# A change to a kernel

A Trainium2 kernel in Tile for eight cores. Each change is traced through the code before it is run; then its result is given, and at the end why.

## The inputs

From the reference program:

~~~python
D_MODEL = 1024
BATCH = 1
SEQ = 4096
DEPTH = 1
CHUNK = 64
N_META = 16
D_MIX = D_MODEL
CONV_WIDTH = 4
LRU_WIDTH = D_MIX // 2
LRU_BLOCKS = 8
LRU_BLOCK = LRU_WIDTH // LRU_BLOCKS
LRU_C = 8.0
DN_HEADS = 4
DN_HEAD_DIM = (D_MIX - LRU_WIDTH) // DN_HEADS
DN_WIDTH = DN_HEADS * DN_HEAD_DIM
N_GROUPS = 4
EXPERTS_PER_GROUP = 8
N_EXPERTS = N_GROUPS * EXPERTS_PER_GROUP
TOP_K = 2
D_EXPERT = D_MODEL // 4
MOE_BLOCK = 256
EPS = 1e-6
PROJ_WIDTH = 2 * LRU_WIDTH + 4 * DN_WIDTH + 2 * DN_HEADS
kernel_name = 'hymba_rglru_gdn_hier_moe_block'
~~~

The reference program's inputs, by name, type and shape, before any split over the cores:

~~~text
x: bfloat16 [1, 4096, 1024]
meta_tokens: bfloat16 [16, 1024]
mix_norm: bfloat16 [1, 1024]
w_in: bfloat16 [1, 1024, 3080]
lru_conv_w: bfloat16 [1, 4, 512]
lru_conv_b: bfloat16 [1, 512]
lru_w_r: bfloat16 [1, 8, 64, 64]
lru_b_r: bfloat16 [1, 512]
lru_w_i: bfloat16 [1, 8, 64, 64]
lru_b_i: bfloat16 [1, 512]
lru_lambda: bfloat16 [1, 512]
lru_out_norm: bfloat16 [1, 512]
dn_conv_w: bfloat16 [1, 4, 1536]
dn_a_log: bfloat16 [1, 4]
dn_dt_bias: bfloat16 [1, 4]
dn_out_norm: bfloat16 [1, 128]
w_out: bfloat16 [1, 1024, 1024]
ffn_norm: bfloat16 [1, 1024]
router_group_w: bfloat16 [1, 1024, 4]
router_group_b: bfloat16 [1, 4]
router_expert_w: bfloat16 [1, 1024, 32]
router_expert_b: bfloat16 [1, 32]
moe_w_gate: bfloat16 [1, 32, 1024, 256]
moe_w_up: bfloat16 [1, 32, 1024, 256]
moe_w_down: bfloat16 [1, 32, 256, 1024]
final_norm: bfloat16 [1024]
~~~

## The kernel

This version passes the check below. Parts that the changes do not touch are left out, as marked.

~~~python
import math
import concourse.bass as bass
from concourse import mybir
from concourse.replica_groups import get_cc_xor_peer_info
F32 = mybir.dt.float32
F32R = mybir.dt.float32r
F16 = mybir.dt.float16
BF16 = mybir.dt.bfloat16
I32 = mybir.dt.int32
ACT = mybir.ActivationFunctionType
OP = mybir.AluOpType
AX = mybir.AxisListType
RG = [list(range(8))]
P = 128
D = 1024
PRE = 16
NT = 512
T0 = PRE + NT
# ... lines 19 to 25 left out
class Mixer:
    def __init__(self, tc, ins, const, keep):
        self.tc, self.nc, self.ins = tc, tc.nc, ins
        self.const, self.keep = const, keep
# ... lines 30 to 121 left out
    def vector_rows(self, sp):
        nc, ins = self.nc, self.ins
# ... lines 124 to 127 left out
        for n, k in (("mix_norm", 8), ("lru_conv_b", 4), ("lru_b_r", 4), ("lru_b_i", 4), ("lru_lambda", 4), ("lru_out_norm", 4), ("dn_out_norm", 1), ("ffn_norm", 8), ("lru_conv_w", 16), ("dn_conv_w", 48)):
            src = ins[n][0, :, :].rearrange("w (k p) -> (w k) p", p=P) if n.endswith("conv_w") else ins[n][0, :].rearrange("(k p) -> k p", p=P)
# ... lines 130 to 143 left out
    def load_group(self, c0):
        t = self.rp.tile([P, 8, 256], F32R, name=f"wg{c0}", tag="wg", bufs=3)
        self.nc.gpsimd.dma_start(out=t[:], in_=self.ins["w_in"][0, :, c0 : c0 + 256].rearrange("(k p) c -> p k c", p=P))
# ... lines 147 to 153 left out
    def phase1(self):
        tc, nc, ins = self.tc, self.nc, self.ins
        pid = self.pid
        keep = self.keep
# ... lines 158 to 162 left out
        tp0 = tpc.__enter__()
        al = tp0.tile([P, 2], BF16, name="al")
        rs0 = tp0.tile([P, 2], F32, name="rs0")
        with tc.sbuf_pool(name="p1i", bufs=1, reuse_waits="tile") as ip, tc.psum_pool(name="p1ip", bufs=2, reuse_waits="tile") as pp, tc.psum_pool(name="p1iq", bufs=1, reuse_waits="tile") as pq:
            xpm = ip.tile([PRE, D], BF16, name="xpm")
            nc.sync.dma_start(out=xpm[:], in_=ins["meta_tokens"][:, :])
            xpx = ip.tile([PRE, D], BF16, name="xpx")
            nc.sync.dma_start(out=xpx[:], in_=ins["x"][0, bass.ds(((pid + 7) % 8) * NT + (NT - PRE), PRE), :])
            xm = ip.tile([P, NC, D], BF16, name="xm")
            for q in range(2):
                nc.sync.dma_start(out=xm[:, 2 * q : 2 * q + 2, :], in_=ins["x"][0, bass.ds(pid * NT + 2 * q * P, 2 * P), :].rearrange("(j p) f -> p j f", p=P))
            wba_b = ip.tile([P, 8, 8], BF16, name="wbab")
            nc.sync.dma_start(out=wba_b[:], in_=ins["w_in"][0, :, 3072:3080].rearrange("(k p) c -> p k c", p=P))
            self.vector_rows(ip)
            V.memset(al[:], 0.0)
            for o in (32, 96):
                nc.sync.dma_start(out=al[o : o + 4, 0:1], in_=ins["dn_a_log"][0:1, :].rearrange("a b -> b a"))
                nc.sync.dma_start(out=al[o : o + 4, 1:2], in_=ins["dn_dt_bias"][0:1, :].rearrange("a b -> b a"))
# ... lines 181 to 187 left out
            xp = ip.tile([PRE, D], BF16, name="xp")
# ... lines 189 to 192 left out
            junk = ip.tile([P, D], BF16, name="junk")
            junk2 = ip.tile([P, D], BF16, name="junk2")
# ... lines 195 to 202 left out
            S.activation(rs[:], ss[:], ACT.Sqrt, bias=self.cvals["eps"], scale=1.0 / D)
# ... lines 204 to 213 left out
            S.copy(out=rsb[:, PRE:], in_=psr[:, 0, :])
            S.copy(out=rsb[:, :PRE], in_=psr[:, 1, :PRE])
# ... lines 216 to 223 left out
        with tc.sbuf_pool(name="p1t", bufs=3, reuse_waits="tile") as tp, tc.psum_pool(name="p1p", bufs=3, reuse_waits="tile") as pp, tc.psum_pool(name="p1q", bufs=1, reuse_waits="tile") as pq:
# ... lines 225 to 239 left out
            def tile(x):
                name, h = seq[x]
                taps = [self.v("dn_conv_w", w * 12 + cols[name][1] + h, True) for w in range(4)]
                raw = raws[x % 3]
                S.copy(out=h2(raw[:, 3:]), in_=pss.pop(x))
                dg = tp.tile([P, 2, P], F32R, name="dgc", tag="dgc")
                for w in range(2):
                    G.tensor_scalar(out=dg[:, w, :], in0=self.idf[:], scalar1=taps[2 + w], scalar2=None, op0=OP.mult)
                if x + 1 < 12:
                    front(x + 1)
                pc = pp.tile([P, 2, 512], F32, name="pcv", tag="pj")
                for w in range(2):
                    for hf in range(2):
                        TE.matmul(pc[:, hf, :HT], lhsT=dg[:, w, :], rhs=raw[:, 2 + w + hf * HT : 2 + w + hf * HT + HT], start=w == 0, stop=w == 1)
                rf = raw[:].bitcast(F32)
                y = tp.tile([P, T0], F32, name="cy", tag="cy", bufs=2)
                V.scalar_tensor_tensor(out=h2(y[:]), in0=h2(rf[:, 1 : 1 + T0]), scalar=taps[1], in1=pc[:, :, :HT], op0=OP.mult, op1=OP.add)
                V.scalar_tensor_tensor(out=y[:], in0=rf[:, 0:T0], scalar=taps[0], in1=y[:], op0=OP.mult, op1=OP.add)
                o = self.qkv.tile([P, T0], F32R, name=f"{name}{h}")
                outs[name].append(o)
                t = tp.tile([P, T0], F32, name="th", tag="t3")
                S.activation(t[:], y[:], ACT.Tanh)
                if name == "v":
                    V.scalar_tensor_tensor(out=o[:], in0=t[:], scalar=1.0, in1=y[:], op0=OP.add, op1=OP.mult)
                else:
                    V.scalar_tensor_tensor(out=o[:].bitcast(F32), in0=t[:], scalar=1.0, in1=y[:], op0=OP.add, op1=OP.mult)
                    sq = sqs[x] = tp.tile([P, T0], F32R, name="sq", tag="t4")
                    S.activation(sq[:], o[:].bitcast(F32), ACT.Square)
            def sums(x):
                sq = sqs.pop(x)
                for hf in range(2):
                    TE.matmul(psn[:, hf, :HT], lhsT=self.selN[:, x, :], rhs=sq[:, hf * HT : (hf + 1) * HT], start=x == 0, stop=x == 7)
# ... lines 272 to 303 left out
            def rows3(alf, lam, sa, sb, sbt):
# ... lines 305 to 309 left out
                G.tensor_scalar(out=cl[:, 2], in0=cl[:, 0], scalar1=0.5 * NT, scalar2=None, op0=OP.mult)
# ... lines 311 to 339 left out
        tpc.__exit__(None, None, None)
        self.lgroups = [self.load_group(0), self.load_group(256), self.load_group(2560)]
    def lru_setup(self):
        nc, ins = self.nc, self.ins
# ... lines 344 to 346 left out
        for m, n in enumerate(("lru_w_r", "lru_w_i")):
            for par in range(2):
                nc.sync.dma_start(out=wrs[64 * par : 64 * par + 64, m, :, :], in_=ins[n][0, :, :, :].rearrange("(t q) c d -> q c t d", q=2)[par])
        for par in range(2):
            nc.gpsimd.tensor_copy(out=wrr[64 * par : 64 * par + 64, :, :, 64 * par : 64 * par + 64], in_=wrs[64 * par : 64 * par + 64, :, :, :])
    def lru_start(self, tp, keep):
        V = self.nc.vector
        self.ltp = tp
        self.lsum = tp.tile([P, 2, NC], F32, name="lsum")
        self.lpay = keep.tile([P, 3, NC], F32, name="lpay")
        self.lru_a, self.lru_b, self.gl, self.zs, self.xcs = [], [], [], [], {}
        self.lraws = [tp.tile([P, 3 + T0], F32R, name=f"lraw{i}") for i in range(2)]
        for r in self.lraws:
            V.memset(r[:, 0:3].bitcast(F32), 0.0)
        self.groups = [self.lgroups[0], self.lgroups[1], self.lgroups[2], None, None, None]
    def lru_front(self, pp, ring, i):
        nc, tp = self.nc, self.ltp
        V, S, G, TE = nc.vector, nc.scalar, nc.gpsimd, nc.tensor
        wg = self.groups[i // 2]
        ldt = tp.tile([P, 3, P], F32R, name="ldt", tag="ldt", bufs=2)
        for w in range(3):
            V.tensor_scalar(out=ldt[:, w, :], in0=self.idf[:], scalar1=self.v("lru_conv_w", w * 4 + i), scalar2=None, op0=OP.mult)
        ps = self.proj(pp, ring, lambda k: wg[:, k, (i % 2) * P : (i % 2 + 1) * P])
        raw = self.lraws[i % 2]
        S.copy(out=h2(raw[:, 3:]), in_=ps)
        y = tp.tile([P, T0], F32, name="cy", tag="cy")
        S.activation(h2(y[:]), ps, ACT.Identity, scale=self.v("lru_conv_w", 12 + i), bias=self.v("lru_conv_b", i))
        pc = pp.tile([P, 2, 512], F32, name="pcv", tag="pj", bufs=ring)
        for w in range(3):
            for hf in range(2):
                TE.matmul(pc[:, hf, :HT], lhsT=ldt[:, w, :], rhs=raw[:, w + hf * HT : w + hf * HT + HT], start=w == 0, stop=w == 2)
        xc = self.xcs[i] = tp.tile([P, T0], F32, name="xc", tag="xc", bufs=2)
        V.tensor_tensor(out=h2(xc[:]), in0=h2(y[:]), in1=pc[:, :, :HT], op=OP.add)
        if i == 1:
            self.groups[3] = self.load_group(2816)
        if i == 3:
            self.groups[4] = self.load_group(512)
    def lru_back(self, pp, ring, i, op):
        nc, tp = self.nc, self.ltp
# ... lines 386 to 417 left out
    def zgate(self, pp, ring, i):
        nc, tp = self.nc, self.ltp
# ... lines 420 to 422 left out
        o = self.dn.tile([P, NT], F32R, name=f"zs{i}")
# ... lines 424 to 432 left out
    def lru(self, pp, mid, step, chunks):
# ... lines 434 to 437 left out
        def decay(i):
            t = self.dn.tile([P, NT], F32, name=f"ac{i}")
            V.tensor_tensor_scan(out=t[:], data0=self.lru_a[i][:, PRE:], data1=self.cvals["zero"].to_broadcast([P, NT]), initial=1.0, op0=OP.mult, op1=OP.add)
# ... lines 441 to 444 left out
        self.lru_front(pp, 3, 2)
# ... lines 446 to 449 left out
        self.lru_front(pp, 3, 3)
# ... lines 451 to 465 left out
        lv = self.lv = self.ltp.tile([P, NC], F32, name="lv")
        V.tensor_tensor(out=lv[:], in0=lsum[:, 0], in1=lsum[:, 1], op=OP.subtract)
        V.tensor_tensor(out=lv[:], in0=lv[:], in1=cl[:, 1], op=OP.mult)
        V.tensor_tensor(out=lv[:], in0=lv[:], in1=cl[:, 2], op=OP.add)
        S.activation(pay[:, 0], lv[:], ACT.Exp)
# ... lines 471 to 479 left out
    def gates(self, pp):
        tc, nc = self.tc, self.nc
        V, S, G = nc.vector, nc.scalar, nc.gpsimd
        for i in range(NC):
# ... lines 484 to 486 left out
            of = o[:, :NT].bitcast(F32)
# ... lines 488 to 492 left out
        S.activation(self.lv[:], self.cvals["one"].to_broadcast([P, NC]), ACT.Ln)
    def phase2(self):
        tc, nc = self.tc, self.nc
        V, S, G, TE = nc.vector, nc.scalar, nc.gpsimd, nc.tensor
        keep = self.keep
# ... lines 498 to 500 left out
        sp = spc.__enter__()
        ppc = tc.psum_pool(name="p2p", bufs=2, reuse_waits="tile")
        pp = ppc.__enter__()
        if True:
# ... lines 505 to 531 left out
            tv = tvc.__enter__()
# ... lines 533 to 536 left out
            for h in range(NH):
# ... lines 538 to 542 left out
                qds.append(d2.tile([P, NT], F32R, name=f"qd{h}"))
# ... lines 544 to 546 left out
            for h in range(NH):
# ... lines 548 to 559 left out
                pqk = pp.tile([P, NC, P], F32, name="pqk", tag="b")
                for i in range(NC):
                    sl = slice(PRE + i * P, PRE + (i + 1) * P)
                    TE.matmul(pk[:, i, :], lhsT=k[:, sl], rhs=k[:, sl], start=True, stop=True)
                    TE.matmul(pqk[:, i, :], lhsT=k[:, sl], rhs=q[:, sl], start=True, stop=True)
                V.tensor_tensor(out=QKD[h][:], in0=pqk[:], in1=DT, op=OP.mult)
                pb = pp.tile([P, NC, P], F32, name="pb2", tag="a", bufs=3)
                TE.matmul(fl(pb), lhsT=self.selB[:, h, :], rhs=rwr[:, PRE:], start=True, stop=True)
                V.tensor_tensor(out=DT, in0=DT, in1=pb[:], op=OP.mult)
                V.tensor_tensor(out=L[:], in0=pk[:], in1=DT, op=OP.mult)
                V.tensor_tensor(out=U[:], in0=L[:], in1=mask(0), op=OP.mult)
                V.tensor_tensor(out=U[:], in0=idh4, in1=U[:], op=OP.subtract)
                ptt = pp.tile(N4, F16, name="ptt", tag="b")
                for i in range(NC):
                    TE.transpose(out=ptt[:, i, :], in_=U[:, i, :], identity=self.idh[:])
                S.copy(out=T[:], in_=ptt[:])
            def factors(h):
                k, v = self.kh[h], self.vh[h]
                L, U, T, Lk, Y, Xw, Xu, Uf = W[h]
                for src, tg in ((k, "a"), (v, "a")):
                    pt = pp.tile(N4, F32R, name="ptk2", tag=tg, bufs=3)
                    for i in range(NC):
                        TE.transpose(out=pt[:, i, :], in_=src[:, PRE + i * P : PRE + (i + 1) * P], identity=self.idr[:])
                    pt = pt[:].bitcast(F32)
                    for i in range(NC):
                        if src is k:
                            S.activation(Xw[:, i, :], pt[:, i, :], ACT.Copy, scale=wf[:, i, h : h + 1])
                        else:
                            S.activation(Xu[:, i, :], pt[:, i, :], ACT.Copy, scale=colm[:, i, h : h + 1])
                    if src is k:
                        V.tensor_tensor(out=kds[h][:], in0=pt, in1=bt(kdf, h), op=OP.mult)
            for lv in range(1, NLEV):
                w = 2 ** lv
                def half(ap, b):
                    return ap.rearrange("p i (n b w) -> p i n b w", b=2, w=w)[:, :, :, b, :]
                for h in range(NH):
                    L, U, T, Lk, Y, A0, A1, Uf = W[h]
                    Lk = Lk[lv % len(Lk)]
                    (G if h < 2 else V).tensor_tensor(out=Lk[:], in0=L[:], in1=mask(lv), op=OP.mult)
                    py = pp.tile(N4, F32, name="py", tag="a", bufs=3)
                    for i in range(NC):
                        TE.matmul(py[:, i, :], lhsT=Lk[:, i, :], rhs=T[:, i, :], start=True, stop=True)
                    S.copy(out=Y[:], in_=py[:])
                    last = lv == NLEV - 1
                    Uh, Th, Yh = half(U[:], 1), half(T[:], 0), half(Y[:], 0)
                    if not last:
                        pt = pp.tile([P, NC, 64 // w, w], F32, name="pt", tag="c")
                        for i in range(NC):
                            TE.matmul(pt[:, i], lhsT=U[:, i, :], rhs=Yh[:, i], start=True, stop=True)
                    pu = pp.tile([P, NC, 64 // w, w], F32, name="pu", tag="b")
                    for i in range(NC):
                        TE.matmul(pu[:, i], lhsT=Y[:, i, :], rhs=Uh[:, i], start=True, stop=True)
                    if last:
                        V.tensor_tensor(out=half(Uf[:], 1), in0=Uh, in1=pu[:], op=OP.subtract)
                        S.copy(out=half(Uf[:], 0), in_=half(U[:], 0))
                    else:
                        V.tensor_tensor(out=Uh, in0=Uh, in1=pu[:], op=OP.subtract)
# ... lines 617 to 629 stand in the diff
                L, U, T, Lk, Y, Xw, Xu, Uf = W[h]
                pw = pp.tile(N4, F32, name="pw", tag="c")
                for i in range(NC):
                    TE.matmul(pw[:, i, :], lhsT=Xw[:, i, :], rhs=Uf[:, i, :], start=True, stop=True)
                if h < 2:
                    S.activation(wT[h][:], pw[:], ACT.Copy, scale=-1.0)
                else:
                    V.tensor_scalar(out=wT[h][:], in0=pw[:], scalar1=-1.0, scalar2=None, op0=OP.mult)
            tvc.__exit__(None, None, None)
            ppc.__exit__(None, None, None)
            self.qkvc.__exit__(None, None, None)
            self.l1c = tc.sbuf_pool(name="l1", bufs=1, side="right", reuse_waits="tile")
            self.l1 = self.l1c.__enter__()
            ppc = tc.psum_pool(name="p2q", bufs=2, reuse_waits="tile")
# ... lines 644 to 649 stand in the diff
            for g in range(2):
                s = cp.tile([P, 2, 2 * P], F32R, name=f"st{g}_0")
                G.memset(s[:, :, :P].bitcast(F32), 0.0)
                G.tensor_copy(out=s[:, :, P:], in_=self.idf[:].unsqueeze(1).to_broadcast([P, 2, P]))
                st[g].append(s)
            def uv(g, i):
                pvs[g] = pp.tile([P, 2, 2 * P], F32, name="pv", tag="a")
                for hh in range(2):
                    h = 2 * g + hh
                    TE.matmul(pvs[g][:, hh, :P], lhsT=W[h][7][:, i, :], rhs=A1all[:, h, i, :], start=hh == 0, stop=False)
            def wv(g, i):
                S0, pv = st[g][i], pvs[g]
                for hh in range(2):
                    h = 2 * g + hh
                    if i:
                        TE.matmul(pv[:, hh, :P], lhsT=wT[h][:, i, :], rhs=S0[:, hh, :P], start=False, stop=False)
                    TE.matmul(pv[:, hh, P:], lhsT=wT[h][:, i, :], rhs=S0[:, hh, P:], start=False, stop=hh == 1)
                se = ses[g] = cp.tile([P, 2, 2 * P], F32, name="se", tag=f"se{g}")
                G.tensor_tensor(out=se[:], in0=S0[:].bitcast(F32), in1=egl[:, i, 2 * g : 2 * g + 2].unsqueeze(2).to_broadcast([P, 2, 2 * P]), op=OP.mult)
                vn = cp.tile([P, 2, 2 * P], F32R, name=f"vn{g}_{i}")
                S.copy(out=vn[:], in_=pv[:])
                vns[g].append(vn)
            def sv(g, i):
                ps = pp.tile([P, 2, 2 * P], F32, name="pst", tag="b")
                for hh in range(2):
                    TE.matmul(ps[:, hh, :], lhsT=kds[2 * g + hh][:, i, :], rhs=vns[g][i][:, hh, :], start=True, stop=True)
                s = cp.tile([P, 2, 2 * P], F32R, name=f"st{g}_{i + 1}")
                V.tensor_tensor(out=s[:], in0=ses[g][:], in1=ps[:], op=OP.add)
                st[g].append(s)
            uv(0, 0)
            uv(1, 0)
            for i in range(NC):
                wv(0, i)
                wv(1, i)
                for g in range(2):
                    sv(g, i)
                    if i + 1 < NC:
                        uv(g, i + 1)
            seg = self.seg = self.rp.tile([P, 2, NH, P], F32R, name="seg")
            pt = pp.tile(N4, F32R, name="ptp", tag="b")
            for h in range(NH):
                TE.transpose(out=pt[:, h, :], in_=st[h // 2][NC][:, h % 2, P:], identity=self.idr[:])
            V.tensor_tensor(out=seg[:, 1], in0=pt[:].bitcast(F32), in1=idb4, op=OP.subtract)
            pf = pp.tile(N4, F32, name="pfx", tag="b")
            for h in range(NH):
                TE.matmul(pf[:, h, :], lhsT=seg[:, 1, h, :], rhs=self.Sprer[:, h, :], start=True, stop=True)
            qs = cp.tile([P, 2, 2 * P], F32, name="se", tag="se0")
            qs = qs[:].rearrange("p a (b f) -> p (a b) f", b=2)
            for g in range(2):
# ... lines 699 to 706 stand in the diff
            R = self.R = keep.tile([P, NH, NT], F32R, name="R")
            for i in range(NC):
                isl = slice(i * P, (i + 1) * P)
                for g in range(2):
                    S0, vn = st[g][i], vns[g][i]
                    po = pp.tile([P, 2, 2, P], F32, name="po", tag="a")
                    for x in range(2):
                        xs = slice(x * P, (x + 1) * P)
                        for hh in range(2):
                            h = 2 * g + hh
                            TE.matmul(po[:, x, hh, :], lhsT=S0[:, hh, xs], rhs=qds[h][:, isl], start=True, stop=False)
                            TE.matmul(po[:, x, hh, :], lhsT=vn[:, hh, xs], rhs=QKD[h][:, i, :], start=False, stop=True)
                    if g:
                        S.copy(out=oloc[:, 2 * g : 2 * g + 2, isl], in_=po[:, 0])
                        S.copy(out=R[:, 2 * g : 2 * g + 2, isl], in_=po[:, 1])
                    else:
                        V.tensor_copy(out=oloc[:, 2 * g : 2 * g + 2, isl], in_=po[:, 0])
                        V.tensor_copy(out=R[:, 2 * g : 2 * g + 2, isl], in_=po[:, 1])
            ppc.__exit__(None, None, None)
            cpc.__exit__(None, None, None)
        spc.__exit__(None, None, None)
    def prefix(self, sp):
        tc, nc = self.tc, self.nc
        V, S, G, TE = nc.vector, nc.scalar, nc.gpsimd, nc.tensor
        rw, rwr = self.rw, self.rwr
        st = {}
        def one(pp):
            def pst(shape, name, dt=F32):
                return pp.tile(shape, dt, name=name, tag="x", bufs=1)
            colp = sp.tile([PRE, P], F32, name="colp")
            pc = pst([PRE, P], "pcp")
            TE.transpose(out=pc[:], in_=rw[:, :PRE], identity=self.idf[:])
            S.copy(out=colp[:], in_=pc[:])
            pgp = pst([P, NH, 2, PRE], "pgp")
            for h in range(NH):
                TE.matmul(pgp[:, h, 0, :], lhsT=self.selG[:, h, :], rhs=rwr[:, :PRE], start=True, stop=True)
                TE.matmul(pgp[:, h, 1, :], lhsT=self.selB[:, h, :], rhs=rwr[:, :PRE], start=True, stop=True)
            gbp = sp.tile([PRE, NH, 2, PRE], F32, name="gbp")
            S.copy(out=gbp[:], in_=pgp[:PRE])
            kf = [k[:].bitcast(F32) for k in self.kh]
            vf = [v[:].bitcast(F32) for v in self.vh]
            N4 = [PRE, NH, PRE]
            dd = sp.tile(N4, F32, name="ddp")
            for h in range(NH):
                V.scalar_tensor_tensor(out=dd[:, h, :], in0=gbp[:, h, 0, :], scalar=colp[:, 32 + h : 33 + h], in1=self.mneg[:PRE, :PRE], op0=OP.subtract, op1=OP.min)
            S.activation(dd[:], dd[:], ACT.Exp)
            V.tensor_tensor(out=dd[:], in0=dd[:], in1=gbp[:, :, 1, :], op=OP.mult)
            pk = pst(N4, "pk")
            for h in range(NH):
                TE.matmul(pk[:, h, :], lhsT=kf[h][:, :PRE], rhs=kf[h][:, :PRE], start=True, stop=True)
            L = sp.tile(N4, F32, name="Lp")
            V.tensor_tensor(out=L[:], in0=pk[:], in1=dd[:], op=OP.mult)
            W4 = [PRE, NH, P]
            f = sp.tile([PRE, NH], F32, name="fp")
            for h in range(NH):
                S.activation(f[:, h : h + 1], colp[:, 32 + h : 33 + h], ACT.Exp, scale=-1.0, bias=gbp[:, h, 0, PRE - 1 : PRE])
            Xu = sp.tile(W4, F32, name="Xup")
# ... lines 764 to 776 left out
        def two(box):
# ... lines 778 to 791 left out
            S.copy(out=T[:], in_=pt[:])
            yield
            for lv in range(1, 4):
                G.tensor_tensor(out=Lk[:], in0=L[:], in1=mask(lv), op=OP.mult)
# ... lines 796 to 798 left out
                S.copy(out=Y[:], in_=py[:])
                yield
                if lv < 3:
# ... lines 802 to 815 left out
            S.copy(out=up[:], in_=pu[:])
# ... lines 817 to 820 left out
            Spre = self.Spre = self.rp.tile([P, NH, P], F32, name="Spre")
            S.activation(Spre[:], pS[:], ACT.Copy, scale=self.is0)
            self.Sprer = sp.tile([P, NH, P], F32R, name="Sprer")
            V.tensor_copy(out=self.Sprer[:], in_=Spre[:])
            yield
        yield two
    def exchange(self, ep, wb, setup):
        tc, nc = self.tc, self.nc
        V, S, G, TE = nc.vector, nc.scalar, nc.gpsimd, nc.tensor
        keep = self.keep
        sg = self.segall = nc.dram_tensor("segall", [8, P, 2 * NH * P], F32)
        aL = self.aL = ep.tile([P, 8, 3, NC], F32, name="aL", bufs=1)
        segs = {}
        def load(c):
            t = segs[c] = ep.tile([P, 2, NH, P], F32, name="sgl", bufs=3)
            nc.sync.dma_start(out=t[:].rearrange("p a b c -> p (a b c)"), in_=sg[c, :, :])
        def step(c):
            t = segs.pop(c)
            Sn = (keep if c == 6 else ep).tile([P, NH, P], F32R, name="St")
            if c == 0:
                V.scalar_tensor_tensor(out=Sn[:], in0=t[:, 0], scalar=self.ms[:, c : c + 1], in1=self.Spre[:], op0=OP.mult, op1=OP.add)
            else:
                pm = ep.tile([P, NH, P], F32R, name="pm")
                V.tensor_scalar(out=pm[:], in0=t[:, 1], scalar1=self.ms[:, c : c + 1], scalar2=None, op0=OP.mult)
                qm = ep.tile([P, NH, P], F32, name="qm")
                V.scalar_tensor_tensor(out=qm[:], in0=t[:, 0], scalar=self.ms[:, c : c + 1], in1=self.St[:].bitcast(F32), op0=OP.mult, op1=OP.add)
                pS = pp.tile([P, NH, P], F32, name="pSc", tag="a")
                for h in range(NH):
                    TE.matmul(pS[:, h, :], lhsT=pm[:, h, :], rhs=self.St[:, h, :], start=True, stop=True)
                V.tensor_tensor(out=Sn[:], in0=pS[:], in1=qm[:], op=OP.add)
            self.St = Sn
            if c + 3 < 7:
                load(c + 3)
        with tc.psum_pool(name="l1p", bufs=2, reuse_waits="tile") as pp:
            with tc.manual_schedule(engines={mybir.EngineType.Activation, mybir.EngineType.Pool}):
                with tc.collective(replica_groups=RG, shared_outs=[sg[:, :, :]], sems=1) as cc:
                    (s0,) = cc.sems
                    n0 = cc.remote_dma_broadcast_einops(sg[:, :, :], self.seg[:].rearrange("p a b c -> p (a b c)").bitcast(F32), remote_sem=s0, repeat="R p f -> S R p f")
                    def mid():
                        cc.wait_inc(s0, n0, acquire=[sg[:, :, :]])
                        for c in range(3):
                            load(c)
                    self.lru(pp, mid, step, [lambda: self.phase3_constants(self.dn, ep), setup, lambda: self.load_wob(wb)])
                with tc.collective(replica_groups=RG, shared_outs=[aL[:]], sems=1) as cc:
                    (s0,) = cc.sems
                    n0 = cc.remote_dma_broadcast_einops(aL[:], self.lpay[:], remote_sem=s0, repeat="R p a b -> S p R a b")
                    self.gates(pp)
                    cc.wait_inc(s0, n0, acquire=[aL[:]])
            hin = self.hin = keep.tile([P, NC], F32, name="hin")
            sc = ep.tile([P, 3, NC, 8], F32, name="sc", bufs=1)
            msb = self.ms[:, 0:7].unsqueeze(1).to_broadcast([P, NC, 7])
            V.memset(sc[:, 0, :, 0:1], 0.0)
            V.tensor_copy(out=sc[:, 1, :, 0], in_=aL[:, 0, 2, :])
            V.scalar_tensor_tensor(out=sc[:, 0, :, 1:8], in0=aL[:, 0:7, 0, :].rearrange("p c i -> p i c"), scalar=-1.0, in1=msb, op0=OP.add, op1=OP.mult)
            V.tensor_scalar(out=sc[:, 0, :, 1:8], in0=sc[:, 0, :, 1:8], scalar1=1.0, scalar2=None, op0=OP.add)
            V.tensor_tensor(out=sc[:, 1, :, 1:8], in0=aL[:, 0:7, 1, :].rearrange("p c i -> p i c"), in1=msb, op=OP.mult)
            V.tensor_tensor_scan(out=sc[:, 2].rearrange("p a b -> p (a b)"), data0=sc[:, 0].rearrange("p a b -> p (a b)"), data1=sc[:, 1].rearrange("p a b -> p (a b)"), initial=0.0, op0=OP.mult, op1=OP.add)
# ... lines 878 to 888 stand in the diff
        selS, selT = self.selS, self.selT = sp.tile([P, 5, P], F32R, name="selS"), sp.tile([64, 5, P], F32R, name="selT")
        tmp = tp.tile([P, 5, P], F32, name="sel5", bufs=1)
        G.memset(tmp[:], 0.0)
        for o in (0, 32):
            G.affine_select(out=tmp[:], in_=tmp[:], pattern=[[1, 5], [-1, P]], compare_op=OP.not_equal, fill=1.0 / P, base=o, channel_multiplier=0)
        G.tensor_scalar(out=tmp[:, 4], in0=tmp[:, 4], scalar1=0.25, scalar2=None, op0=OP.mult)
        G.tensor_copy(out=selS[:], in_=tmp[:])
        G.memset(tmp[:], 0.0)
        for o in (0, -32):
            G.affine_select(out=tmp[:], in_=tmp[:], pattern=[[-1, 5], [0, P]], compare_op=OP.not_equal, fill=1.0, base=o, channel_multiplier=1)
        G.tensor_copy(out=selT[:], in_=tmp[:64])
    def phase3(self, moe=None):
        tc, nc = self.tc, self.nc
        V, S, G, TE = nc.vector, nc.scalar, nc.gpsimd, nc.tensor
        hin, wo, oT = self.hin, self.wo, self.oloc
        with tc.sbuf_pool(name="p3", bufs=1, reuse_waits="tile") as sp, tc.sbuf_pool(name="p3t", bufs=2, reuse_waits="tile") as tp, tc.psum_pool(name="p3p", bufs=2, reuse_waits="tile") as pp:
            selS, selT = self.selS, self.selT
            psn = pp.tile([P, NT], F32, name="psn3", tag="n", bufs=1)
            for h in range(NH):
                po = pp.tile([P, NT], F32, name="po3", tag="b")
                TE.matmul(po[:], lhsT=self.St[:, h, :], rhs=self.R[:, h, :], start=True, stop=True)
                V.tensor_tensor(out=oT[:, h, :], in0=oT[:, h, :], in1=po[:], op=OP.add)
                sq = tp.tile([P, NT], F32R, name="lsq")
                S.activation(sq[:], oT[:, h, :], ACT.Square)
                TE.matmul(psn[:], lhsT=selS[:, h, :], rhs=sq[:], start=h == 0, stop=False)
                G.tensor_tensor(out=self.zs[h][:].bitcast(F32), in0=oT[:, h, :], in1=self.zs[h][:].bitcast(F32), op=OP.mult)
            for i in range(NC):
                V.scalar_tensor_tensor(out=self.gl[i][:, :NT].bitcast(F32), in0=self.acc[i][:], scalar=hin[:, i : i + 1], in1=self.lru_b[i][:, PRE:], op0=OP.mult, op1=OP.add)
                sq = tp.tile([P, NT], F32R, name="lsq")
                S.activation(sq[:], self.gl[i][:, :NT].bitcast(F32), ACT.Square)
                TE.matmul(psn[:], lhsT=selS[:, 4, :], rhs=sq[:], start=False, stop=i == NC - 1)
            rn = sp.tile([64, NT], F32, name="rn3")
            S.activation(rn[:], psn[:64, :], ACT.Ln, bias=self.cvals["eps"][:64])
            S.activation(rn[:], rn[:], ACT.Exp, scale=-0.5)
            rnr = sp.tile([64, NT], F32R, name="rnr3")
            V.tensor_copy(out=rnr[:], in_=rn[:])
            V.tensor_tensor(out=rnr[32:, :], in0=rn[32:, :], in1=rnr[32:, :].bitcast(F32), op=OP.subtract)
            ys = []
            for x in (4, 0, 1, 2, 3):
                pb = pp.tile([P, NT], F32, name="pb3", tag="b")
                TE.matmul(pb[:], lhsT=selT[:, x, :], rhs=rnr[:], start=True, stop=True)
                if x == 4:
                    for i in range(NC):
                        V.scalar_tensor_tensor(out=self.gl[i][:, :NT], in0=self.gl[i][:, :NT].bitcast(F32), scalar=self.v("lru_out_norm", i), in1=pb[:], op0=OP.mult, op1=OP.mult)
                        ys.append(self.gl[i])
                else:
                    V.scalar_tensor_tensor(out=self.zs[x][:], in0=self.zs[x][:].bitcast(F32), scalar=self.v("dn_out_norm", 0, True), in1=pb[:], op0=OP.mult, op1=OP.mult)
                    ys.append(self.zs[x])
            if moe is not None:
                moe.route_begin(sp, tp, pp)
            for j in range(NC):
                for hf in range(2):
                    pl = pp.tile([P, 512], F32, name="pl", tag="c")
                    for i in range(8):
                        TE.matmul(pl[:], lhsT=ys[i][:, j * P : (j + 1) * P], rhs=wo[:, i, hf * 512 : hf * 512 + 512], start=i == 0, stop=i == 7)
                    V.tensor_tensor(out=self.h[:, j, hf * 512 : hf * 512 + 512], in0=pl[:], in1=self.xm[:, j, hf * 512 : hf * 512 + 512], op=OP.add)
                if moe is not None:
                    moe.route_tile(j)
def h2(ap):
    return ap.rearrange("p (a b) -> p a b", a=2)
def run_mixer(tc, ins, const, keep, hook=None):
    m = Mixer(tc, ins, const, keep)
    m.hook, m.moe = hook, None
    rpc = tc.sbuf_pool(name="rp", bufs=1, side="right", reuse_waits="tile")
    m.rp = rpc.__enter__()
    qkvc = tc.sbuf_pool(name="qkv", bufs=1, side="right", reuse_waits="tile")
    m.qkv = qkvc.__enter__()
    m.qkvc = qkvc
    with tc.sbuf_pool(name="e1", bufs=1, reuse_waits="tile") as m.e1:
        m.constants()
        m.phase1()
    with tc.sbuf_pool(name="dn2", bufs=1, reuse_waits="tile") as m.d2:
        m.phase2()
    m.mcc = tc.sbuf_pool(name="mc", bufs=1, reuse_waits="tile")
    mc = m.mcc.__enter__()
    with tc.sbuf_pool(name="dnp", bufs=1, reuse_waits="tile") as m.dn:
        wbc = tc.sbuf_pool(name="wob", bufs=1, reuse_waits="tile")
        wb = wbc.__enter__()
        with tc.sbuf_pool(name="ext", bufs=2, reuse_waits="tile") as ep:
            m.exchange(ep, wb, (lambda: hook(m, mc, 1)) if hook is not None else (lambda: []))
# ... lines 969 to 981 stand in the diff
            hook(m, wts, 2)
        m.phase3(m.moe)
    return m
NE = 4
NBS = 14
NBM = 36
U32 = mybir.dt.uint32
class Moe:
    def __init__(self, m, const, keep):
        self.m = m
        self.tc, self.nc, self.ins = m.tc, m.nc, m.ins
        self.const, self.keep = const, keep
    def weights(self, wp):
# ... lines 995 to 1002 stand in the diff
            nc.sync.dma_start(out=self.wd[:, e, :, :], in_=ins["moe_w_down"][0, bass.ds(pid + 8 * e, 1), :, :].rearrange("a (k p) c -> p (a k) c", p=P))
    def zero(self, src):
        self.yd = self.nc.dram_tensor("ydense", [8 * NT, D], BF16)
        zt = self.const.tile([P, 256], BF16, name="zt")
        self.nc.gpsimd.tensor_scalar(out=zt[:], in0=src, scalar1=0.0, scalar2=None, op0=OP.mult)
        for q in range(8):
            self.nc.sync.dma_start(out=self.yd[q * NT : (q + 1) * NT, :].rearrange("(p j) (a f) -> p (j a) f", p=P, f=256), in_=zt[:].unsqueeze(1).to_broadcast([P, 16, 256]))
    def setup(self, sp, pp):
        nc, ins, m = self.nc, self.ins, self.m
        V, S, G, TE = nc.vector, nc.scalar, nc.gpsimd, nc.tensor
        c = self.cpool
        onb = c.tile([P, P], BF16, name="onb")
        V.memset(onb[:], 1.0)
        tri = c.tile([P, P], BF16, name="tri")
        G.memset(tri[:], 1.0)
        G.affine_select(out=tri[:], in_=tri[:], pattern=[[1, P]], compare_op=OP.is_gt, fill=0.0, base=0, channel_multiplier=-1)
        self.onb, self.tri = onb, tri
        iof = c.tile([P, P], F32, name="iof")
        G.iota(iof[:], pattern=[[1, P]], base=0, channel_multiplier=0, allow_small_or_imprecise_dtypes=True)
        iop = c.tile([P, 1], F32, name="iop")
        G.iota(iop[:], pattern=[[0, 1]], base=0, channel_multiplier=1, allow_small_or_imprecise_dtypes=True)
        self.iof, self.iop = iof, iop
        self.iob = c.tile([P, P], BF16, name="iob")
        G.tensor_copy(out=self.iob[:], in_=iof[:])
        pidf = c.tile([P, 1], F32, name="pidf")
        V.tensor_copy(out=pidf[:], in_=iof[:, bass.ds(m.pid, 1)])
        self.pidf = pidf
        self.fnb = c.tile([P, D], BF16, name="fnb")
        self.fin = c.tile([P, D], BF16, name="fin")
        self.rbb = c.tile([P, 36], F32, name="rbb")
        rb = c.tile([P, 36], BF16, name="rb16")
        nc.sync.dma_start(out=self.fnb[:], in_=ins["ffn_norm"][0:1, :].to_broadcast([P, D]))
        nc.sync.dma_start(out=self.fin[:], in_=ins["final_norm"][:].rearrange("(a b) -> a b", a=1).to_broadcast([P, D]))
        nc.sync.dma_start(out=rb[:, 0:4], in_=ins["router_group_b"][0:1, :].to_broadcast([P, 4]))
        nc.sync.dma_start(out=rb[:, 4:36], in_=ins["router_expert_b"][0:1, :].to_broadcast([P, 32]))
        G.tensor_copy(out=self.rbb[:], in_=rb[:])
        wrb = c.tile([P, 8, 36], BF16, name="wrbb")
        nc.sync.dma_start(out=wrb[:, :, 0:4], in_=ins["router_group_w"][0, :, :].rearrange("(k p) c -> p k c", p=P))
        nc.sync.dma_start(out=wrb[:, :, 4:36], in_=ins["router_expert_w"][0, :, :].rearrange("(k p) c -> p k c", p=P))
        self.wr = c.tile([P, 8, 36], F32R, name="wr")
        for k in range(8):
            G.tensor_scalar(out=self.wr[:, k, :], in0=wrb[:, k, :], scalar1=m.v("ffn_norm", k), scalar2=None, op0=OP.mult)
    def route_begin(self, sp, tp, pp):
        tc, nc, m = self.tc, self.nc, self.m
        keep = self.keep
        self.sp, self.tp, self.pp = sp, tp, pp
        self.u2all = nc.dram_tensor("u2all", [8 * NT, D], BF16)
        self.ss = sp.tile([P, NC], F32, name="ss2")
        self.lg = self.cpool.tile([P, NC, 8], F32, name="lg")
        nc.gpsimd.memset(self.lg[:], -3.0e38)
        self.le = self.cpool.tile([P, NC, 32], F32, name="le")
        self.ma = self.cpool.tile([P, 8, NC, 5], F32, name="ma")
        self.ccm = tc.collective(replica_groups=RG, shared_outs=[self.ma[:], self.u2all[:, :]], sems=2)
        self.cc = self.ccm.__enter__()
        self.n1 = 0
    def route_tile(self, j):
        nc, m = self.nc, self.m
        V, S, G, TE = nc.vector, nc.scalar, nc.gpsimd, nc.tensor
        tp, pp, h, ss, lg, le = self.tp, self.pp, m.h, self.ss, self.lg, self.le
        u2 = (tp if j < NC - 1 else self.cpool).tile([P, D], BF16, name="u2" if j < NC - 1 else "u2z")
        rs = ss[:, j : j + 1]
        S.activation(u2[:], h[:, j, :], ACT.Square, scale=D ** -0.5, accum_out=rs)
# ... lines 1065 to 1073 left out
        for q in range(2):
# ... lines 1075 to 1077 left out
            S.copy(out=hT[:, 4 * q : 4 * q + 4, :], in_=pt[:])
# ... lines 1079 to 1083 left out
    def route(self, sp):
        tc, nc, m = self.tc, self.nc, self.m
        V, S, G, TE = nc.vector, nc.scalar, nc.gpsimd, nc.tensor
        keep, lg, le = self.keep, self.lg, self.le
# ... lines 1088 to 1126 left out
        self.ccm.__exit__(None, None, None)
        rx = keep.tile([P, NC, 2], F32, name="rx")
        tl = sp.tile([P, NC], F32, name="tl")
        G.iota(tl[:], pattern=[[P, NC]], base=0, channel_multiplier=1, allow_small_or_imprecise_dtypes=True)
        for k in range(2):
            V.scalar_tensor_tensor(out=rx[:, :, k], in0=meta[:, :, 1 + k], scalar=float(NT), in1=tl[:], op0=OP.mult, op1=OP.add)
        self.rxi = keep.tile([P, NC, 2], I32, name="rxi")
        V.tensor_copy(out=self.rxi[:], in_=rx[:])
    def index(self, sp, pp):
        nc, m = self.nc, self.m
        V, S, G, TE = nc.vector, nc.scalar, nc.gpsimd, nc.tensor
        keep = self.keep
# ... lines 1139 to 1207 left out
        self.gt = keep.tile([P, NBM], F32, name="gt")
# ... lines 1209 to 1211 left out
        self.ig = keep.tile([P, NBM], I32, name="ig")
# ... lines 1213 to 1215 left out
        self.isc = keep.tile([P, NBM], I32, name="isc")
# ... lines 1217 to 1221 left out
        self.eid = keep.tile([P, NBM], I32, name="eid")
        V.tensor_copy(out=self.eid[:], in_=ef[:])
        self.nbi = keep.tile([P, 1], I32, name="nbi")
        V.tensor_copy(out=self.nbi[:], in_=end[:, 3:4])
    def fetch(self, tp, pp, ig):
        nc, m = self.nc, self.m
        xg = tp.tile([P, D], BF16, name="xg", bufs=4)
# ... lines 1229 to 1235 left out
    def hidden(self, tp, pp, xT, eid):
# ... lines 1237 to 1239 left out
        for f in range(4):
            for k in range(8):
                nc.tensor.matmul(pg[:, f, :], lhsT=self.wgu[:, bass.ds(e, 1), k, f * P : (f + 1) * P].rearrange("p a c -> p (a c)"), rhs=xT[:, k, :], start=k == 0, stop=k == 7)
# ... lines 1243 to 1247 left out
    def down(self, tp, pp, hT, e, gt, isc):
        nc = self.nc
        y = tp.tile([P, D], BF16, name="ymoe", bufs=3)
        py = pp.tile([P, 2, 512], F32, name="pym", tag="y")
        for hf in range(2):
            for k in range(2):
                nc.tensor.matmul(py[:, hf, :], lhsT=hT[:, k, :], rhs=self.wd[:, bass.ds(e, 1), k, hf * 512 : hf * 512 + 512].rearrange("p a c -> p (a c)"), start=k == 0, stop=k == 1)
        nc.scalar.activation(y[:, 0:512], py[:, 0, :], ACT.Copy, scale=gt)
        nc.vector.tensor_scalar(out=y[:, 512:], in0=py[:, 1, :], scalar1=gt, scalar2=None, op0=OP.mult)
        nc.gpsimd.indirect_dma_start(out=self.yd[:, :], out_offset=bass.IndirectOffsetOnAxis(isc, 0), in_=y[:], in_offset=None, bounds_check=8 * NT - 1, oob_is_err=False)
    def blocks(self, tp, pp, lo, hi):
        xs, hs = {}, {}
        for b in range(lo, hi + 3):
            if b < hi:
                xs[b] = self.fetch(tp, pp, self.ig[:, b : b + 1])
            c = b - 2
            if lo <= c < hi:
                hs[c] = self.hidden(tp, pp, xs.pop(c), self.eid[0:1, c : c + 1])
            c = b - 3
            if lo <= c < hi:
                self.down(tp, pp, *hs.pop(c), self.gt[:, c : c + 1], self.isc[:, c : c + 1])
    def experts(self, tp, pp):
        tc, nc = self.tc, self.nc
        self.yr = nc.dram_tensor("yret", [8 * NT, D], BF16)
# ... lines 1272 to 1287 left out
    def finish(self, sp, tp, pp, out):
# ... lines 1289 to 1292 left out
        fo = sp.tile([P, 8, NC, D], BF16, name="fo")
        ss = sp.tile([P, NC], F32, name="ss3")
        h = m.h
        with tc.collective(replica_groups=RG, shared_outs=[fo[:]], sems=NC) as cc:
            for j in range(NC):
                rs = []
                for k in range(2):
                    r = tp.tile([P, D], BF16, name=f"r{k}")
# ... lines 1301 to 1308 left out
                S.activation(yf, h[:, j, :], ACT.Square, scale=D ** -0.5, accum_out=ss[:, j : j + 1])
# ... lines 1310 to 1327 left out
def kernel(tc, ins, outs):
    with tc.sbuf_pool(name="const", bufs=1, reuse_waits="tile") as const, tc.sbuf_pool(name="keep", bufs=1, reuse_waits="tile") as keep:
        box = []
        def hook(m, pool, stage):
            if stage == 0:
                box.append(Moe(m, const, keep))
# ... lines 1334 to 1342 left out
        m = run_mixer(tc, ins, const, keep, hook)
# ... lines 1344 to 1349 left out
        m.wtc.__exit__(None, None, None)
        with tc.sbuf_pool(name="ms3", bufs=1, reuse_waits="tile") as sp, tc.sbuf_pool(name="mt3", bufs=4, reuse_waits="tile") as tp, tc.psum_pool(name="mp3", bufs=2, reuse_waits="tile") as pp:
            moe.finish(sp, tp, pp, outs[0])
        m.hpc.__exit__(None, None, None)
        m.wopc.__exit__(None, None, None)
        m.mcc.__exit__(None, None, None)
~~~

## The check

Each version is built for the chip and then run in the instruction-level simulator with its race detector on. The run must end, and the outputs must be finite and agree with the reference within bounds. A version can fail by a data race, a semaphore race, a deadlock, NaN or inf, wrong values, a read of memory that it has not written, or a refusal by the build. The simulator fills memory that was never written with NaN and refuses most reads of bytes that still belong to an earlier tile. Tile gives a tile its slot at its first write; tiles of one tag take their slots in the order in which the code first writes them, while other ready work may be reordered; a deadlock over slots is found when the kernel is built.

## Change 1, to the kernel above

~~~diff
--- before.py
+++ after.py
@@ -617,13 +617,12 @@
                         V.tensor_tensor(out=Th, in0=Th, in1=pt[:], op=OP.subtract)
                 if lv <= NH:
                     factors(lv - 1)
-                if lv == 2:
+                if lv == 1:
                     pre = self.prefix(sp)
                     next(pre)(pp)
-                if lv == 3:
                     box = [pp]
                     steps = next(pre)(box)
-                if lv >= 3:
+                else:
                     for _ in range(3):
                         next(steps, None)
             for h in range(NH):
@@ -644,6 +643,8 @@
             pp = ppc.__enter__()
             cpc = tc.sbuf_pool(name="p2c", bufs=1, reuse_waits="tile")
             cp = cpc.__enter__()
+            self.lru_start(self.l1, keep)
+            self.lru_front(pp, 2, 0)
             ms = tc.manual_schedule(engines={mybir.EngineType.PE})
             ms.__enter__()
             st, vns, pvs, ses = [[], []], [[], []], {}, {}
@@ -699,8 +700,6 @@
                 V.tensor_tensor(out=qs[:, 2 * g : 2 * g + 2], in0=st[g][NC][:, :, :P].bitcast(F32), in1=self.Spre[:, 2 * g : 2 * g + 2], op=OP.add)
             V.tensor_tensor(out=seg[:, 0].bitcast(F32), in0=pf[:], in1=qs, op=OP.add)
             ms.__exit__(None, None, None)
-            self.lru_start(self.l1, keep)
-            self.lru_front(pp, 2, 0)
             self.lru_back(pp, 2, 0, keep)
             self.lru_front(pp, 2, 1)
             oloc = self.oloc = keep.tile([P, NH, NT], F32, name="oloc")
@@ -878,11 +877,13 @@
             V.tensor_copy(out=hin[:], in_=sc[:, 2, :, 7])
     def load_wob(self, wp):
         wo = self.wob = wp.tile([P, 8, D], BF16, name="wob")
-        self.nc.sync.dma_start(out=wo[:], in_=self.ins["w_out"][0, :, :].rearrange("(k p) c -> p k c", p=P))
-    def cast_wo(self, wp):
-        wo = self.wo = wp.tile([P, 8, D], F32R, name="wo")
-        for k in range(8):
-            self.nc.scalar.copy(out=wo[:, k, :], in_=self.wob[:, k, :])
+        self.nc.gpsimd.dma_start(out=wo[:], in_=self.ins["w_out"][0, :, :].rearrange("(k p) c -> p k c", p=P))
+    def cast_wo(self, lo, hi):
+        for k in range(lo, hi):
+            if k < 2:
+                self.nc.scalar.copy(out=self.wo[:, k, :], in_=self.wob[:, k, :])
+            else:
+                self.nc.gpsimd.tensor_copy(out=self.wo[:, k, :], in_=self.wob[:, k, :])
     def phase3_constants(self, sp, tp):
         nc = self.nc
         G = nc.gpsimd
@@ -969,13 +970,14 @@
         m.l1c.__exit__(None, None, None)
         rpc.__exit__(None, None, None)
         m.wopc = tc.sbuf_pool(name="wop", bufs=1, side="right", reuse_waits="tile")
-        m.cast_wo(m.wopc.__enter__())
+        m.wo = m.wopc.__enter__().tile([P, 8, D], F32R, name="wo")
+        m.cast_wo(0, 8)
+        wbc.__exit__(None, None, None)
         m.hpc = tc.sbuf_pool(name="hp", bufs=1, side="right", reuse_waits="tile")
         m.hp = m.hpc.__enter__()
         m.h = m.hp.tile([P, NC, D], F32, name="hx")
         m.xm = m.hp.tile([P, NC, D], BF16, name="xm2")
         tc.nc.sync.dma_start(out=m.xm[:], in_=ins["x"][0, bass.ds(m.pid * NT, NT), :].rearrange("(j p) f -> p j f", p=P))
-        wbc.__exit__(None, None, None)
         m.wtc = tc.sbuf_pool(name="wts", bufs=1, side="right", reuse_waits="tile")
         wts = m.wtc.__enter__()
         if hook is not None:
@@ -995,8 +997,6 @@
         nc, ins, pid = self.nc, self.ins, self.m.pid
         self.wgu = wp.tile([P, NE, 8, 512], BF16, name="wgu")
         self.wd = wp.tile([P, NE, 2, D], BF16, name="wd")
-        nc.gpsimd.tensor_copy(out=self.wgu[0:1, :, 0, 0:257:256], in_=self.m.wo[0:1, 7, 0:8].rearrange("p (a b) -> p a b", b=2).bitcast(F32))
-        nc.gpsimd.tensor_copy(out=self.wd[0:1, :, 0, 0:1], in_=self.m.wo[0:1, 7, 0:4].rearrange("p (a b) -> p a b", b=1).bitcast(F32))
         for e in range(NE):
             nc.sync.dma_start(out=self.wgu[:, e, :, 0:256], in_=ins["moe_w_gate"][0, bass.ds(pid + 8 * e, 1), :, :].rearrange("a (k p) c -> p (a k) c", p=P))
             nc.sync.dma_start(out=self.wgu[:, e, :, 256:512], in_=ins["moe_w_up"][0, bass.ds(pid + 8 * e, 1), :, :].rearrange("a (k p) c -> p (a k) c", p=P))
~~~

### Trace

1. The hunks, in order.
 - Hunk 1: the calls to `self.prefix(sp)`, `next(pre)(pp)` and `next(pre)(box)` move to `lv == 1`. The `next(steps, None)` triples run for every other level. PSUM tag "x" and `sp` tiles are touched.
 - Hunks 2 and 3: `lru_start` and `lru_front(pp, 2, 0)` move above the PE `manual_schedule`. They touch `l1`, `lpay` in `keep`, and PSUM tag "pj" of pool `p2q`.
 - Hunk 4: the `load_wob` DMA goes to the gpsimd queue. `cast_wo(lo, hi)` splits its slices between ScalarE (k < 2) and GpSimd (k >= 2).
 - Hunk 5: `m.wo` is made in `run_mixer`, `cast_wo(0, 8)` is called, and `wbc.__exit__` comes before `hpc` and `xm2`.
 - Hunk 6: the two Pool copies from `m.wo` into `wgu` and `wd` are removed.

2. Generator protocol of hunk 1: does every name exist before its use? At lv=1, `pre` is created. The first `next` returns `one`, which is called with `pp`. The second reaches `yield two`, and `two(box)` makes the generator `steps`. None of `two`'s body runs yet. At lv=2 the `else` branch makes the first three `next` calls on a bound `steps`. Names hold.

3. Are there enough steps to produce `Spre` and `Sprer`? NLEV is not printed. The halving `64 // w` with w = 2 ** lv, and a last level that omits `pt`, fit lv up to 6 on 128-wide blocks. The old code stepped at lv 3..6, which is 12 calls. The new code steps at lv 2..6, which is 15. For any NLEV the new count is three above the old one, and `next(steps, None)` tolerates exhaustion. The body of `two` that the old 12 calls finished is finished again, before `qkvc.__exit__`.

4. Are the inputs of `one` ready at lv=1? It reads `rw`, `rwr`, `selG`, `selB`, `mneg`, `idf`, `kh` and `vh`. `rwr` and `selB` are read in the earlier `for h in range(NH)` loop (`rhs=rwr[:, PRE:]`), which also uses `k`. `wf`, `colm` and `kdf` are read by `factors(0)`, which the code writes before the prefix call in the same trip. Lines 764 to 776 and 778 to 791 are left out. Nothing printed in the level loop creates a new name that the prefix would need: level work writes U, T, Lk, Y, Xw, Xu, `kds` and Uf, and the printed prefix makes its own `Lp`, `ddp` and `gbp`. The printed reads are covered.

5. PSUM at lv=1..2: do the tags fit? A tile [P, NC, P] F32 is 4·128·4 = 2048 bytes, one bank. Tag "a" has 3, "b" 2, "c" 2, and "x" 1 through `bufs=1`, which makes 8 banks. The Trainium skill gives 8 banks per partition. The same tags lived in this pool when the prefix started at lv=2, so only the time of the first write moves. In "x", pcp is read by `S.copy(out=colp...)`, then pgp is written, then read into gbp, then pk. Each reader depends only on its own tile, so the single slot turns over without a cycle.

6. Moved `lru_front(…, 0)`: does it read anything made between the two positions? It uses `self.groups` and `lraws`, both set in `lru_start` one line above it. `groups[0]` is `lgroups[0] = load_group(0)`, from the end of phase 1. `self.idf` and `self.v(...)` are already used in phase 1. `lru_start` needs `self.l1`, entered a few lines earlier, and `keep`. It uses neither `st`, `seg` nor `ms`. The pool `pp` is the new `p2q`, entered just above. All inputs precede.

7. `l1` is on the right side, where `qkv` was just closed. Can the earlier writes to `lraw0`, `cy` or `xc` meet a live reader of q, k or v? The printed readers in `phase2` are the pk/pqk matmuls, the transposes in `factors`, and the prefix's `kf`/`vf`; the code has all of them before `qkvc.__exit__`. The printed second half reads `qds`, `kds`, `QKD` and `W` instead. The release of each tile depends on all its accessors, so an early first write waits for them. No reader is lost.

8. Slots in `p2q`. `pcv` is [P, 2, 512] F32, 4096 bytes, two banks; ring 2 makes four. "a" and "b" at [P, 2, 256] F32 take one bank each, two slots each, four. The sum is eight and all fit together as before. For i=0 the projection tile (body left out) is read by `S.copy` and `S.activation`; `pcv` is read by the V add. Neither reader needs a PE instruction inside the manual region, so the fixed PE order cannot close a cycle through "pj". `xc` has two slots: `xcs[0]` stays until `lru_back(…, 0)`, and `lru_front(…, 1)` takes the second. `cy` of i=0 is freed by the V add before i=1. The group-0 slot of "wg" is still freed by fronts 0 and 1 before `load_group(2816)`.

9. `load_wob` on gpsimd: is the DMA legal? The tile is BF16, and the old HWDGE load into the same tile did no cast, because the Trainium skill ties casts to SWDGE; so source and tile share a dtype. The pattern is 1024 rows of 2 KiB, the row count of `load_group` on the same queue. Legal.

10. That DMA now lies in the Pool's manual order. Could it hold up something it waits for? It is the third chunk in `self.lru(...)`, after `phase3_constants` and `setup`. Its slot in `wob` waits at most for tiles of pools closed before `exchange`, all of whose accessors come earlier in the code. Nothing there needs a later Pool instruction. The body of `lru`, lines 434 to 479, is partly left out; the printed parts give no reverse wait.

11. `cast_wo`: k=0,1 on ScalarE, k=2..7 on GpSimd. Operands are SBUF to SBUF, BF16 to F32R, all 128 partitions; no PSUM is involved, so the Pool restriction does not apply. The F32R output of a Pool copy also occurs at `G.tensor_copy(out=selS[:], in_=tmp[:])`. Slices k=0..7 are disjoint and cover all of `wo` [P, 8, D]. Phase 3 reads `wo[:, i, ...]` for i=0..7, under the name `m.wo`, set before the hook and before `phase3`. The loaded `wob` is read only here in the printed code.

12. Early `wbc.__exit__`: `ext` has closed, so `wob` is the top of the left side, and the exit follows the eight casts in the code. A later tile over those bytes waits for the casts on both engines through the release of `wob`. The `hp` and `wop` pools are on the right; closing the left pool sooner only adds room.

13. Removed Pool writes in `weights`: did they supply data? They touched `wgu[0:1, :, 0, 0:257:256]` and `wd[0:1, :, 0, 0:1]`. The loop e=0..3 loads columns 0:256 and 256:512 of `wgu` and all of `wd`, so each such element was overwritten. They did order the loads behind the cast of `wo[.., 7, ..]`. Is that order needed? The loads do not read `wo`. If `wgu` reuses bytes of `wob`, `seg` or `aL`, the first write, now a sync DMA, takes the slot and carries the release waits itself, as the `xm2` DMA does. Remote writes into `aL` end at `cc.wait_inc(s0, n0, acquire=[aL[:]])`, before those pools close. The edge governed timing alone.

14. Weighing. No printed line yields a missing writer, a lost wait or an over-full memory. The riskiest new access is the sync load of `wgu` without the Pool copy in front, closed by the full overwrite in the `for e in range(NE)` loads and by the tile releases after `cast_wo(0, 8)`. What remains is the Pool-queue DMA within the manual schedule, where a deadlock would be the likeliest failure. The forecast is a pass.

Verdict before the run: it passes the check (chance of passing: 83 in 100).

### Result

The version passed the check.

## Why change 1 passed

A near version was refused by the build:

~~~text
ValueError: Not enough space for pool "p3t" with 16 kb per partition, max_allocated=0 in MemoryType.SB. There was 4.59375 kb per partition left
Pool allocated at kernel.py:988
~~~

From that version to this one:

~~~diff
--- before.py
+++ after.py
@@ -881,5 +881,8 @@
     def cast_wo(self, lo, hi):
         for k in range(lo, hi):
-            self.nc.scalar.copy(out=self.wo[:, k, :], in_=self.wob[:, k, :])
+            if k < 2:
+                self.nc.scalar.copy(out=self.wo[:, k, :], in_=self.wob[:, k, :])
+            else:
+                self.nc.gpsimd.tensor_copy(out=self.wo[:, k, :], in_=self.wob[:, k, :])
     def phase3_constants(self, sp, tp):
         nc = self.nc
@@ -907,5 +910,5 @@
                 TE.matmul(po[:], lhsT=self.St[:, h, :], rhs=self.R[:, h, :], start=True, stop=True)
                 V.tensor_tensor(out=oT[:, h, :], in0=oT[:, h, :], in1=po[:], op=OP.add)
-                sq = tp.tile([P, NT], F32R, name="lsq", bufs=4)
+                sq = tp.tile([P, NT], F32R, name="lsq")
                 S.activation(sq[:], oT[:, h, :], ACT.Square)
                 TE.matmul(psn[:], lhsT=selS[:, h, :], rhs=sq[:], start=h == 0, stop=False)
@@ -913,5 +916,5 @@
             for i in range(NC):
                 V.scalar_tensor_tensor(out=self.gl[i][:, :NT].bitcast(F32), in0=self.acc[i][:], scalar=hin[:, i : i + 1], in1=self.lru_b[i][:, PRE:], op0=OP.mult, op1=OP.add)
-                sq = tp.tile([P, NT], F32R, name="lsq", bufs=4)
+                sq = tp.tile([P, NT], F32R, name="lsq")
                 S.activation(sq[:], self.gl[i][:, :NT].bitcast(F32), ACT.Square)
                 TE.matmul(psn[:], lhsT=selS[:, 4, :], rhs=sq[:], start=False, stop=i == NC - 1)
@@ -919,5 +922,4 @@
             S.activation(rn[:], psn[:64, :], ACT.Ln, bias=self.cvals["eps"][:64])
             S.activation(rn[:], rn[:], ACT.Exp, scale=-0.5)
-            self.cast_wo(3, 8)
             rnr = sp.tile([64, NT], F32R, name="rnr3")
             V.tensor_copy(out=rnr[:], in_=rn[:])
@@ -970,5 +972,6 @@
         m.wopc = tc.sbuf_pool(name="wop", bufs=1, side="right", reuse_waits="tile")
         m.wo = m.wopc.__enter__().tile([P, 8, D], F32R, name="wo")
-        m.cast_wo(0, 3)
+        m.cast_wo(0, 8)
+        wbc.__exit__(None, None, None)
         m.hpc = tc.sbuf_pool(name="hp", bufs=1, side="right", reuse_waits="tile")
         m.hp = m.hpc.__enter__()
@@ -981,5 +984,4 @@
             hook(m, wts, 2)
         m.phase3(m.moe)
-        wbc.__exit__(None, None, None)
     return m
 NE = 4
~~~

What the near version broke is how long `wob` lives. Its tile `[P, 8, D]` in BF16 is 8 · 1024 · 2 = 16384 bytes, 16 KiB per partition. Here `m.cast_wo(0, 8)` reads all of it, and `wbc.__exit__(None, None, None)` follows at once, before `phase3` opens `p3t`.

The near version cast only `cast_wo(0, 3)` there, left `cast_wo(3, 8)` to `phase3`, and so closed `wbc` only after `m.phase3(m.moe)`. The message reports `p3t` needing 16 kb with 4.59375 kb left. Its `lsq` tiles, 512 · 4 = 2 KiB each, also had `bufs=4` instead of 2, 4 KiB more. Without that, `p3t` would need 12 kb, still above 4.59375, so the `lsq` edit alone would not have sufficed. Freeing `wob` gives about 20.59375 kb, enough for either size; this is arithmetic from the message, not run separately.

The rule, from the message, is that a pool must fit the space still free at its allocation. The passing kernel before the change was protected by a `wbc.__exit__` after the `xm2` load, also ahead of `phase3`.

Closing early loses no data: the eight casts on ScalarE and GpSimd cover `wo`, precede the exit, and later tiles wait for `wob`'s release.

On a chip. No chip run of this version is shown, and a pass in the simulator leaves that open.

The trace in hindsight. The forecast was right. Step 12 decided it: the exit "follows the eight casts in the code" and "only adds room"; no byte sum was made, and the near run's message supplies one.

Step 13 is false in "Remote writes into `aL` end at `cc.wait_inc`": by default that call executes nothing and makes later accesses to `aL` wait for the count. The reads of `aL` that fill `sc` wait for it, and the release of `aL` follows those readers.

Step 5 is false in "Each reader depends only on its own tile": the V read of `pk` also takes `dd`, which is made from `gbp` and `colp`, the copies of `pgp` and `pcp`. Those come from earlier tiles of tag "x", so the single slot still turns over without a cycle.

Steps 2, 3, 4, 6, 8 and 10 rest partly on left-out lines: `yield one`, NLEV, the body of `two`, `proj` and parts of `lru`. The pass settles the doubt of step 14 about a deadlock from the Pool-queue DMA, for the build and simulator.

To carry over. When a change moves the exit of a staging pool or splits the casts that read it, check that its last reader and its exit come before the next large pools open, or else add its bytes to what they need.
